# A change to a kernel

A Trainium2 kernel in Tile for eight cores. Each change is traced through the code before it is run; then its result is given, and at the end why.

## The inputs

From the reference program:

~~~python
D_MODEL = 1024
BATCH = 1
SEQ = 256
DEPTH = 2
DEC_BATCH = 1
DEC_SEQ = 256
PAST_LEN = 128
CHUNK = 128
A_GROUPS = 8
A_WIDTH = D_MODEL
A_GROUP_DIM = A_WIDTH // A_GROUPS
B_HEADS = 8
B_HEAD_DIM = D_MODEL // (2 * B_HEADS)
B_WIDTH = B_HEADS * 2 * B_HEAD_DIM
Q_BLOCK = 128
ATTN_SCALE = B_HEAD_DIM ** -0.5
N_BUCKETS = 32
MAX_DIST = 128
D_FF = 2816
CONV_W = 3
EPS = 1e-6
SPLITS = (A_WIDTH, 2 * A_WIDTH, 2 * A_WIDTH + B_WIDTH, 2 * A_WIDTH + 2 * B_WIDTH,
          2 * A_WIDTH + 3 * B_WIDTH, 2 * A_WIDTH + 3 * B_WIDTH + D_MODEL)
IN_COLS = 2 * A_WIDTH + 3 * B_WIDTH + 2 * D_MODEL
kernel_name = "hybrid_sgu_diffattn_encoder"
_drawn_inputs = setup_float32
def setup_float32(seed: int = 0) -> dict:
    key = jax.random.key(0)
    ks = jax.random.split(key, 20)
    f32 = jnp.float32
    nrm = lambda k, shape, scale: jax.random.normal(k, shape, f32) * scale
    return {
        "x_prompt": nrm(ks[0], (BATCH, SEQ, D_MODEL), 1.0),
        "x_sample": nrm(ks[1], (DEC_BATCH, DEC_SEQ, D_MODEL), 1.0),
        "rel_bias": nrm(ks[2], (N_BUCKETS, B_HEADS), 0.5),
        "g_mix": 1.0 + nrm(ks[3], (DEPTH, D_MODEL), 0.02),
        "w_in": nrm(ks[4], (DEPTH, D_MODEL, IN_COLS), D_MODEL ** -0.5),
        "sgu_g": 1.0 + nrm(ks[5], (DEPTH, A_WIDTH), 0.02),
        "sgu_w": nrm(ks[6], (DEPTH, A_GROUPS, CHUNK, CHUNK), 0.5 * CHUNK ** -0.5),
        "sgu_b": 1.0 + nrm(ks[7], (DEPTH, A_GROUPS, CHUNK), 0.1),
        "lam_qk": nrm(ks[8], (DEPTH, 4, B_HEAD_DIM), 0.1),
        "sub_g": 1.0 + nrm(ks[9], (DEPTH, 2 * B_HEAD_DIM), 0.02),
        "w_br": nrm(ks[10], (DEPTH, 2, A_WIDTH, D_MODEL), A_WIDTH ** -0.5),
        "w_out": nrm(ks[11], (DEPTH, D_MODEL, D_MODEL), D_MODEL ** -0.5),
        "g_ffn": 1.0 + nrm(ks[12], (DEPTH, D_MODEL), 0.02),
        "w_up": nrm(ks[13], (DEPTH, D_MODEL, 2 * D_FF), D_MODEL ** -0.5),
        "conv_w": nrm(ks[14], (DEPTH, CONV_W, 2 * D_FF), CONV_W ** -0.5),
        "conv_b": nrm(ks[15], (DEPTH, 2 * D_FF), 0.02),
        "w_down": nrm(ks[16], (DEPTH, D_FF, D_MODEL), D_FF ** -0.5),
        "g_final": 1.0 + nrm(ks[17], (D_MODEL,), 0.02),
    }
def setup_float32(seed=0):
    import zlib
    import numpy as np
    out = dict(_drawn_inputs(seed))
    spreads = {}
    factors = {'sgu_g': 8.0, 'sub_g': 5.281, 'g_ffn': 3.088, 'conv_b': 2.908, 'g_final': 2.869}
    for name, (base, spread) in spreads.items():
        noise = np.random.default_rng([zlib.crc32(name.encode()), seed]).standard_normal(out[name].shape)
        drawn = base * np.exp(spread * noise) if base else spread * noise
        out[name] = __import__('jax').numpy.asarray(drawn.astype(out[name].dtype))
    for name, factor in factors.items():
        out[name] = (out[name] * factor).astype(out[name].dtype)
    return out
def setup_inputs():
    return {k: jnp.asarray(v).astype(jnp.bfloat16) for k, v in setup_float32(0).items()}
~~~

## The kernel

This version passes the check below.

~~~python
import bisect
import math
from contextlib import ExitStack
import ml_dtypes
import numpy as np
import concourse.bass as bass
from concourse import mybir
ALL = [list(range(8))]
F32 = mybir.dt.float32
BF = mybir.dt.bfloat16
AF = mybir.ActivationFunctionType
OP = mybir.AluOpType
AX = mybir.AxisListType
C8 = ("core_a", "core_b", "hbm")
EPS = 1e-6
def input_shard_spec():
    return {
        "rel_bias": (None, C8),
        "sgu_g": (None, C8),
        "sgu_w": (None, C8, None, None),
        "sgu_b": (None, C8, None),
        "w_br": (None, None, None, C8),
        "w_out": (None, None, C8),
        "g_ffn": (None, C8),
        "w_down": (None, None, C8),
        "g_final": (C8,),
    }
def _bucket(rel):
    n = abs(rel)
    ret = 16 if rel > 0 else 0
    if n < 8:
        return ret + n
    for i, lim in enumerate((12, 16, 23, 32, 46, 64, 91)):
        if n < lim:
            return ret + 8 + i
    return ret + 15
def _tables():
    onehot = np.zeros((32, 511), np.float32)
    for j in range(511):
        onehot[_bucket(j - 255), j] = 1.0
    ident = np.eye(128, dtype=np.float32)
    both = np.concatenate([ident, ident[::-1]], axis=1)
    return onehot.astype(ml_dtypes.bfloat16), both.astype(ml_dtypes.bfloat16)
ENG = mybir.EngineType
MM = 0.131
class Op:
    def __init__(self, eng, dur, deps, fn, alloc, table, name):
        self.eng, self.dur, self.deps, self.fn = eng, dur, deps, fn
        self.alloc, self.table, self.name = alloc, table, name
        self.users, self.prio, self.start, self.end = [], 0.0, None, None
        self.last = None
        self.t = None
class Plan:
    LAT = {"PE": 0.2, "ACT": 0.16, "DVE": 0.1, "POOL": 0.08, "W": 0.75, "X": 0.45}
    BANKS = {"mm": 4, "at": 2, "sm": 2}
    def __init__(self):
        self.ops = []
    def add(self, eng, dur, deps, fn, alloc=None, table=None, name=""):
        deps = [d for d in deps if d is not None]
        op = Op(eng, dur, deps, fn, alloc, table, name)
        for d in deps:
            d.users.append(op)
        self.ops.append(op)
        return op
    def place(self):
        for op in reversed(self.ops):
            tail = max((u.prio for u in op.users), default=0.0)
            op.prio = op.dur + self.LAT[op.eng] + tail
        left = {op: len(op.deps) for op in self.ops}
        cand = [op for op in self.ops if not op.deps]
        free = dict.fromkeys(("PE", "ACT", "DVE", "POOL", "DMA"), 0.0)
        banks = {k: [0.0] * n for k, n in self.BANKS.items()}
        held = {}
        table = None
        order = []
        while cand:
            best = {}
            for op in cand:
                res = "DMA" if op.eng in "WX" else op.eng
                rdy = 0.0
                for d in op.deps:
                    same = d.eng == op.eng and op.eng == "PE"
                    rdy = max(rdy, d.end + (0.0 if same else self.LAT[d.eng]))
                if op.eng == "X":
                    rdy += 0.4
                elif op.eng == "W":
                    rdy += 1.4
                if op.alloc:
                    if not banks[op.alloc]:
                        continue
                    rdy = max(rdy, min(banks[op.alloc]))
                est = max(rdy, free[res])
                if op.table and table not in (None, op.table):
                    est += 1.0
                best.setdefault(res, []).append((est, op))
            if not best:
                raise RuntimeError("plan is stuck")
            res = min(best, key=lambda r: min(e for e, _ in best[r]))
            first = min(e for e, _ in best[res])
            est, op = max(((e, o) for e, o in best[res] if e <= first + 0.12), key=lambda eo: eo[1].prio)
            cand.remove(op)
            if op.alloc:
                b = banks[op.alloc]
                b.sort()
                i = max(bisect.bisect_right(b, est) - 1, 0)
                b.pop(i)
                held[op] = len(op.users)
            extra = 0.0
            if op.table:
                if table not in (None, op.table):
                    extra = 0.28
                table = op.table
            op.start = est
            op.end = est + op.dur + extra
            free[res] = op.end
            order.append(op)
            for d in set(op.deps):
                if d in held:
                    held[d] -= op.deps.count(d)
                    if held[d] == 0:
                        del held[d]
                        banks[d.alloc].append(max(u.end for u in d.users) + 0.15)
            for u in op.users:
                left[u] -= 1
                if left[u] == 0:
                    cand.append(u)
        assert len(order) == len(self.ops), "plan has a cycle"
        lead = {"W": 1.3, "X": 0.4}
        order.sort(key=lambda o: o.start - lead.get(o.eng, 0.0))
        return order
class Net:
    def __init__(self, tc, ins, outs, st):
        self.tc, self.nc, self.ins, self.outs = tc, tc.nc, ins, outs
        self.pool = st.enter_context(tc.tile_pool(name="keep", bufs=1))
        self.psum = st.enter_context(tc.tile_pool(name="psum", bufs=2, space=bass.MemoryType.PSUM))
        self.n = 0
        self.made = {}
        self.plan = Plan()
    def keep(self, shape, dt, name):
        return self.pool.tile(shape, dt, name=name)
    def tmp(self, shape, dt, name, bufs=1):
        return self.pool.tile(shape, dt, name=name, tag=name, bufs=bufs)
    def bank(self, tag, shape, dt=F32):
        return self.psum.tile(shape, dt, name=tag, tag=tag, bufs=Plan.BANKS[tag])
    def op(self, eng, dur, deps, fn, **kw):
        return self.plan.add(eng, dur, deps, fn, **kw)
    def load(self, dur, out, in_, deps=()):
        return self.op("W", dur, list(deps), lambda o: self.nc.sync.dma_start(out=out, in_=in_), name="load")
    def gather(self, dur, dst, src, deps):
        def go(o):
            cc = self.cc
            s = cc.sems[self.n]
            self.n += 1
            inc = cc.remote_dma_broadcast_einops(dst, src(), remote_sem=s, repeat="R p f -> S p R f")
            return cc.wait_inc(s, inc, acquire=[dst])
        return self.op("X", dur, deps, go, name="gather")
    def alloc(self):
        keep = self.keep
        mk = lambda sh, dt, nm: [keep(sh, dt, f"{nm}{b}") for b in range(2)]
        b0, b1, b2 = (mk([128, 8, 256], BF, f"ring{i}_") for i in range(3))
        self.ybuf, self.mbuf = [b0, b1], b2
        self.fbuf = [b0, b1, b2]
        self.xa = mk([128, 8, 256], BF, "xa")
        self.xb = mk([128, 8, 256], BF, "xb")
        self.xg0 = self.fin = self.xb
        self.ssa = [mk([128, 8, 2], F32, f"ssa{l}_") for l in range(2)]
        self.ssb = [mk([128, 8, 2], F32, f"ssb{l}_") for l in range(2)]
        self.ssv = [mk([128, 8, 2], F32, f"ssv{l}_") for l in range(2)]
        sh = []
        for g in (*self.fbuf, self.xa, self.xb, *self.ssa, *self.ssb, *self.ssv):
            sh += [t[:] for t in g]
        self.shared = sh
        self.x32 = mk([128, 256], F32, "x32_")
        self.qpad = mk([128, 2, 256], BF, "qpad")
        self.uppad = [[keep([128, 2, 258], BF, f"up{b}{i}") for i in range(3)] for b in range(2)]
        self.xtok = mk([128, 2, 1024], BF, "xtok")
        self.xown = mk([128, 2, 128], BF, "xown")
    def first_loads(self):
        nc, ins = self.nc, self.ins
        oh, ij = _tables()
        d_oh = nc.inline_tensor(oh, name="onehot_tab")
        d_ij = nc.inline_tensor(ij, name="ident_tab")
        self.oh_sb = self.keep([32, 511], BF, "oh")
        ij_sb = self.keep([128, 256], BF, "ij")
        self.ident, self.flip = ij_sb[:, 0:128], ij_sb[:, 128:256]
        self.g0 = self.keep([8, 128], BF, "g0row")
        names = ("x_prompt", "x_sample")
        xsrc = [ins[nm][0].rearrange("(c p) d -> p c d", p=128) for nm in names]
        def act(dur, out, in_):
            return self.op("W", dur, [], lambda o: nc.scalar.dma_start(out=out, in_=in_), name="first")
        self.l_x = [[None, None], [None, None]]
        self.l_x[0][0] = act(0.76, self.xtok[0][:, 0, :], xsrc[0][:, 0, :])
        self.l_ij = act(0.18, ij_sb[:], d_ij[:])
        self.l_x[0][1] = act(0.76, self.xtok[0][:, 1, :], xsrc[0][:, 1, :])
        self.l_g0 = act(0.02, self.g0[:], ins["g_mix"][0].rearrange("(k p) -> k p", p=128))
        for c in range(2):
            self.l_x[1][c] = act(0.76, self.xtok[1][:, c, :], xsrc[1][:, c, :])
        self.pid = pid = nc.sync.partition_id()
        self.weights(0)
        self.rb_sb = self.keep([32, 1], BF, "rbias")
        self.l_oh = [
            self.load(0.1, self.oh_sb[:], d_oh[:]),
            self.load(0.02, self.rb_sb[:], ins["rel_bias"][:, :]),
        ]
        own = bass.ds(pid * 128, 128)
        self.l_own = [self.load(0.36, self.xown[b][:], xsrc[b][:, :, own]) for b in range(2)]
        rows = self.rows = self.keep([8, 128], BF, "rows")
        self.l_rows = [
            self.load(0.01, rows[0:1, :], ins["g_mix"][1:2, own]),
            self.load(0.01, rows[1:3, :], ins["g_ffn"][:, :]),
            self.load(0.01, rows[3:5, :], ins["sgu_g"][:, :]),
            self.load(0.01, rows[5:7, :], ins["sub_g"][:, :]),
            self.load(0.01, rows[7:8, :], ins["g_final"][:].rearrange("(o c) -> o c", o=1)),
        ]
        self.crow = self.keep([16, 352], BF, "crow")
        self.l_crow = []
        for h in range(2):
            cols = bass.ds(pid * 352 + 2816 * h, 352)
            self.l_crow.append(
                self.load(0.01, self.crow[6 * h : 6 * h + 6, :], ins["conv_w"][:, :, cols].rearrange("l t c -> (l t) c"))
            )
            self.l_crow.append(self.load(0.01, self.crow[12 + 2 * h : 14 + 2 * h, :], ins["conv_b"][:, cols]))
        self.lamq = self.keep([128, 2, 4, 64], BF, "lamq")
        self.l_lam = self.load(
            0.36, self.lamq[:].rearrange("p l j d -> p (l j d)"),
            ins["lam_qk"][:, :, :].rearrange("l j d -> (l j d)").partition_broadcast(128),
        )
        self.sgub = self.keep([128, 2, 128], BF, "sgub")
        self.l_sgub = self.load(
            0.2, self.sgub[:].rearrange("p l t -> p (l t)"),
            ins["sgu_b"][:, 0, :].rearrange("l t -> (l t)").partition_broadcast(128),
        )
        self.sguw = self.keep([128, 2, 128], BF, "sguw")
        self.l_sguw = self.load(0.36, self.sguw[:], ins["sgu_w"][:, 0, :, :].rearrange("l t s -> t l s"))
        self.weights(1)
    def weights(self, l):
        keep, ins = self.keep, self.ins
        if l == 0:
            self.wv, self.wq, self.wbr, self.wo, self.wu, self.wd = [], [], [], [], [], []
            self.l_wv, self.l_wq, self.l_wbr, self.l_wo, self.l_wu, self.l_wd = [], [], [], [], [], []
        self.wv.append(keep([128, 8, 2, 128], BF, f"wv{l}"))
        self.wq.append([keep([128, 8, 128], BF, f"wq{l}_{j}") for j in range(5)])
        self.wbr.append(keep([128, 2, 8, 128], BF, f"wbr{l}"))
        self.wo.append(keep([128, 8, 128], BF, f"wo{l}"))
        self.wu.append(keep([128, 8, 2, 352], BF, f"wu{l}"))
        self.wd.append(keep([128, 8, 3, 128], BF, f"wd{l}"))
        src = ins["w_in"][l].rearrange("(k p) (j c) -> p k j c", p=128, c=1024)
        win = lambda dst, j: self.load(1.46, dst, src[:, :, j, bass.ds(self.pid * 128, 128)])
        self.l_wv.append([win(self.wv[l][:, :, i, :], j) for i, j in enumerate((1, 4))])
        self.l_wq.append([win(self.wq[l][i][:], j) for i, j in enumerate((2, 3, 0, 5, 6))])
        self.l_wbr.append([
            self.load(1.46, self.wbr[l][:, n, :, :], ins["w_br"][l, n].rearrange("(k p) c -> p k c", p=128))
            for n in range(2)
        ])
        self.l_wo.append(self.load(1.46, self.wo[l][:], ins["w_out"][l].rearrange("(k p) c -> p k c", p=128)))
        src2 = ins["w_up"][l].rearrange("(k p) (h c) -> p k h c", p=128, h=2)
        self.l_wu.append([
            self.load(1.0, self.wu[l][:, 4 * g : 4 * g + 4, h, :], src2[:, 4 * g : 4 * g + 4, h, bass.ds(self.pid * 352, 352)])
            for h in range(2) for g in range(2)
        ])
        src3 = ins["w_down"][l].rearrange("(r q) c -> q r c", q=352)
        self.l_wd.append([])
        for i in range(3):
            n = 128 if i < 2 else 96
            self.l_wd[l].append(self.load(1.46 * n / 128, self.wd[l][0:n, :, i, :], src3[128 * i : 128 * i + n, :, :]))
    def setup(self):
        nc, op = self.nc, self.op
        keep = self.keep
        self.ones = keep([128, 128], BF, "ones")
        nc.vector.memset(self.ones[:], 1.0)
        self.mhalf = keep([128, 2], F32, "mhalf")
        nc.gpsimd.memset(self.mhalf[:], -0.5)
        for b in range(2):
            nc.gpsimd.memset(self.qpad[b][:], 0.0)
            for i in range(3):
                nc.gpsimd.memset(self.uppad[b][i][:, :, 0:1], 0.0)
                nc.gpsimd.memset(self.uppad[b][i][:, :, 257:258], 0.0)
        self.g0c = keep([128, 8], F32, "g0c")
        self.cols = keep([128, 8], F32, "cols")
        self.conv = keep([128, 3, 16], F32, "convc")
        self.subg = keep([128, 2], F32, "subg")
        self.lam = keep([128, 2], F32, "lam")
        self.toep = keep([128, 384], BF, "toep")
        self.wst = keep([128, 2, 128], BF, "wst")
        hold = {}
        def tr(key, dst_shape, items):
            def go(o):
                hold[key] = self.bank("sm", dst_shape, BF)
                for dst, src, n in items(hold[key]):
                    r = nc.tensor.transpose(dst, src, self.ident[0:n, 0:n])
                return r
            return go
        p = op("PE", 0.1, [self.l_g0, self.l_ij], tr("g0", [128, 8], lambda t: [(t[:], self.g0[:], 8)]), alloc="sm")
        self.r_g0 = op("DVE", 0.1, [p], lambda o: nc.vector.tensor_copy(self.g0c[:], hold["g0"][:]))
        p = op("PE", 0.1, [*self.l_rows, self.l_ij], tr("rows", [128, 8], lambda t: [(t[:], self.rows[:], 8)]), alloc="sm")
        def cols(o):
            nc.vector.tensor_copy(self.cols[:], hold["rows"][:])
            for l in range(2):
                li = 0.8 - 0.6 * math.exp(-0.3 * l)
                r = nc.vector.tensor_scalar(
                    self.subg[:, l : l + 1], self.cols[:, 5 + l : 6 + l], 1.0 - li, None, op0=OP.mult
                )
            return r
        self.r_cols = op("DVE", 0.4, [p], cols)
        sizes = (128, 128, 96)
        p = op(
            "PE", 0.3, [*self.l_crow, self.l_ij],
            tr("conv", [128, 3, 16], lambda t: [
                (t[0:n, i, :], self.crow[:, 128 * i : 128 * i + n], 16) for i, n in enumerate(sizes)
            ]), alloc="sm",
        )
        def convc(o):
            for i, n in enumerate(sizes):
                r = nc.vector.tensor_copy(self.conv[0:n, i, :], hold["conv"][0:n, i, :])
            return r
        self.r_conv = op("DVE", 0.3, [p], convc)
        lexp = keep([128, 2, 2], F32, "lexp")
        lsum = keep([128, 4], F32, "lsum")
        def lam1(o):
            prod = keep([128, 2, 2, 64], F32, "lprod")
            nc.vector.tensor_tensor(prod[:], self.lamq[:, :, 0:4:2, :], self.lamq[:, :, 1:4:2, :], op=OP.mult)
            return nc.vector.tensor_reduce(lsum[:], prod[:].rearrange("p l j d -> p (l j) d"), axis=AX.X, op=OP.add)
        def lam2(o):
            for l in range(2):
                li = 0.8 - 0.6 * math.exp(-0.3 * l)
                d = keep([128, 1], F32, f"ld{l}")
                nc.vector.tensor_tensor(d[:], lexp[:, l, 1:2], lexp[:, l, 0:1], op=OP.subtract)
                r = nc.vector.tensor_scalar(self.lam[:, l : l + 1], d[:], -li, None, op0=OP.add)
            return r
        a = op("DVE", 0.8, [self.l_lam], lam1)
        a = op(
            "ACT", 0.2, [a],
            lambda o: nc.scalar.activation(lexp[:].rearrange("p l j -> p (l j)"), lsum[:], AF.Exp), table="exp",
        )
        self.r_lam = op("DVE", 0.5, [a], lam2)
        tb = keep([1, 512], BF, "tb")
        dt = nc.dram_tensor("bias_line", (1, 512), BF)
        def bias1(o):
            hold["b"] = self.bank("sm", [1, 511])
            return nc.tensor.matmul(hold["b"][:], self.rb_sb[:], self.oh_sb[:], start=True, stop=True)
        p = op("PE", 0.4, self.l_oh, bias1, alloc="sm")
        p = op("DVE", 0.6, [p], lambda o: nc.vector.tensor_copy(tb[:, 0:511], hold["b"][:]))
        p = self.load(0.02, dt[:, 0:511], tb[:, 0:511], [p])
        line = dt[:, :]
        self.r_toep = self.load(0.3, self.toep[:], bass.AP(line.tensor, 0, [[1, 128], [1, 384]]), [p])
        p = op(
            "PE", 0.2, [self.l_sguw, self.l_ij],
            tr("w", [128, 2, 128], lambda t: [(t[:, l, :], self.sguw[:, l, :], 128) for l in range(2)]), alloc="sm",
        )
        self.r_wst = op("DVE", 0.33, [p], lambda o: nc.vector.tensor_copy(self.wst[:], hold["w"][:]))
    def x_first(self, b):
        nc, op = self.nc, self.op
        xt = self.xtok[b]
        ss = self.tmp([128, 2], F32, f"ss0{b}")
        sq, xg = [], []
        for c in range(2):
            def square(o, c=c):
                junk = self.tmp([128, 1024], BF, "sqj")
                return nc.scalar.activation(junk[:], xt[:, c, :], AF.Square, accum_out=ss[:, c : c + 1])
            sq.append(op("ACT", 1.04, [self.l_x[b][c]], square))
            def flip(o, c=c):
                o.t = self.bank("mm", [128, 8, 128], BF)
                for k in range(8):
                    r = nc.tensor.transpose(o.t[:, k, :], xt[:, c, 128 * k : 128 * k + 128], self.ident)
                return r
            p = op("PE", 0.9, [self.l_x[b][c], self.l_ij], flip, alloc="mm")
            def scale(o, c=c, p=p):
                gb = self.g0c[:].unsqueeze(2).to_broadcast([128, 8, 128])
                return nc.vector.tensor_tensor(self.xg0[b][:, :, 128 * c : 128 * c + 128], p.t[:], gb, op=OP.mult)
            xg.append(op("DVE", 1.14, [p, self.r_g0], scale))
        def own(o):
            o.t = self.bank("mm", [128, 2, 128], BF)
            for c in range(2):
                r = nc.tensor.transpose(o.t[:, c, :], self.xown[b][:, c, :], self.ident)
            return r
        p = op("PE", 0.2, [self.l_own[b], self.l_ij], own, alloc="mm")
        x0 = op(
            "ACT", 0.28, [p],
            lambda o: nc.scalar.activation(self.x32[b][:].rearrange("p (c t) -> p c t", c=2), p.t[:], AF.Copy),
        )
        return dict(x=xg, ss=sq, ssap=ss, x32=x0)
    def power(self, deps, ms, name):
        r = self.tmp([128, 2], F32, name)
        o = self.op("POOL", 0.68, deps, lambda o: self.nc.gpsimd.tensor_tensor(r[:], ms[:], self.mhalf[:], op=OP.pow))
        return o, r
    def norm(self, b, key, deps, gathered, ssap=None, bcast=True):
        nc, op = self.nc, self.op
        ms = self.tmp([128, 2], F32, f"ms{b}{key}")
        def mean(o):
            s = ssap
            if s is None:
                s = self.tmp([128, 2], F32, f"s8{b}{key}")
                nc.vector.tensor_reduce(s[:], gathered[:].rearrange("p r c -> p c r"), axis=AX.X, op=OP.add)
            return nc.vector.tensor_scalar(ms[:], s[:], 1.0 / 1024, EPS, op0=OP.mult, op1=OP.add)
        o_ms = op("DVE", 0.28, deps, mean)
        o_r, r = self.power([o_ms], ms, f"r{b}{key}")
        if not bcast:
            return o_ms, ms, o_r, r, None, None
        dg = self.tmp([128, 2, 128], BF, f"dgr{b}")
        def diag(o):
            for c in range(2):
                i = nc.vector.tensor_scalar(dg[:, c, :], self.ident, r[:, c : c + 1], None, op0=OP.mult)
            return i
        o_d = op("DVE", 0.33, [o_r], diag)
        def spread(o):
            o.t = self.bank("sm", [128, 256])
            return nc.tensor.matmul(o.t[:], self.ones[:], dg[:].rearrange("p c t -> p (c t)"), start=True, stop=True)
        o_p = op("PE", MM, [o_d], spread, alloc="sm")
        rb = self.tmp([128, 256], F32, f"rb{b}{key}")
        o_rb = op("ACT", 0.264, [o_p], lambda o: nc.scalar.activation(rb[:], o_p.t[:], AF.Copy))
        return o_ms, ms, o_r, r, o_rb, rb
    def mms(self, deps, first, shape, items, tag="mm", parts=None):
        nc = self.nc
        def go(o):
            if first is None:
                o.t = self.bank(tag, shape)
            else:
                o.t = first.t
            for out, w, x, a, z in items(o.t):
                r = nc.tensor.matmul(out, w, x, start=a, stop=z)
            return r
        n = parts
        deps = list(deps) + ([first] if first is not None else [])
        return self.op("PE", n, deps, go, alloc=tag if first is None else None)
    def layer_mix(self, b, l, xin):
        nc, op = self.nc, self.op
        xg = self.xg0[b] if l == 0 else self.xb[b]
        xdeps = xin["x"]
        o_ms, ms, o_r, rt, o_rb, rb = self.norm(b, "m", xin["ss"], self.ssb[0][b], ssap=xin.get("ssap"))
        wv = self.wv[l]
        o_v = []
        for c in range(2):
            o_v.append(
                self.mms(
                    [*xdeps, *self.l_wv[l]], o_v[0] if o_v else None, [128, 2, 256],
                    lambda t, c=c: [
                        (t[:, c, :], xg[:, k, 128 * c : 128 * c + 128], wv[:, k, :, :].rearrange("p j c -> p (j c)"), k == 0, k == 7)
                        for k in range(8)
                    ], parts=8 * MM,
                )
            )
        ssv = self.tmp([128, 2], F32, f"ssvl{b}")
        vr = self.tmp([128, 2, 128], BF, f"vraw{b}")
        vb = self.tmp([128, 2, 128], BF, f"vb{b}")
        def squares(o):
            for c in range(2):
                junk = self.tmp([128, 128], BF, "sqv")
                r = nc.scalar.activation(junk[:], o_v[0].t[:, c, 0:128], AF.Square, accum_out=ssv[:, c : c + 1])
            return r
        o_sq = op("ACT", 0.5, o_v, squares)
        x_sv = self.gather(0.03, self.ssv[l][b][:], lambda: ssv[:], [o_sq])
        o_vr = op("DVE", 0.331, o_v, lambda o: nc.vector.tensor_copy(vr[:], o_v[0].t[:, :, 0:128]))
        def vscale(o):
            for c in range(2):
                r = nc.scalar.activation(vb[:, c, :], o_v[0].t[:, c, 128:256], AF.Copy, scale=rt[:, c : c + 1])
            return r
        o_vb = op("ACT", 0.5, [*o_v, o_r], vscale)
        def proj(js):
            first, outs = None, []
            for i, j in enumerate(js):
                o = self.mms(
                    [*xdeps, self.l_wq[l][j]], first, [128, 2, 256],
                    lambda t, i=i, j=j: [
                        (t[:, i, :], self.wq[l][j][:, k, :], xg[:, k, :], k == 0, k == 7) for k in range(8)
                    ], parts=8 * MM,
                )
                first = first or o
                outs.append(o)
            return outs
        o_qk = proj((0, 1))
        q, kk = self.qpad[b], self.tmp([128, 256], BF, f"kk{b}")
        def qscale(o):
            for m in range(2):
                sl = slice(64 * m, 64 * m + 64)
                r = nc.vector.scalar_tensor_tensor(
                    q[sl, m, :], o_qk[0].t[sl, 0, :], 0.125, rb[sl, :], op0=OP.mult, op1=OP.mult
                )
            return r
        o_q = op("DVE", 0.67, [o_qk[0], o_rb], qscale)
        o_k = op(
            "DVE", 0.335, [*o_qk, o_rb],
            lambda o: nc.vector.tensor_tensor(kk[:], o_qk[0].t[:, 1, :], rb[:], op=OP.mult),
        )
        o_u = proj((2,))
        u = self.tmp([128, 256], BF, f"u{b}")
        o_us = op(
            "DVE", 0.335, [*o_u, o_rb], lambda o: nc.vector.tensor_tensor(u[:], o_u[0].t[:, 0, :], rb[:], op=OP.mult)
        )
        o_g = proj((3, 4))
        gs = self.tmp([128, 2, 256], BF, f"gs{b}")
        tg = self.tmp([128, 2, 256], BF, f"tg{b}")
        o_gs = op(
            "DVE", 0.6, [*o_g, o_rb],
            lambda o: nc.vector.tensor_tensor(
                gs[:], o_g[0].t[:], rb[:].unsqueeze(1).to_broadcast([128, 2, 256]), op=OP.mult
            ),
        )
        o_tg = op("ACT", 0.52, [o_gs], lambda o: nc.scalar.activation(tg[:], gs[:], AF.Tanh, scale=0.5))
        mv = self.tmp([128, 2], F32, f"svm{b}")
        def vmean(o):
            e = self.tmp([128, 2], F32, f"sve{b}")
            s8 = self.tmp([128, 2], F32, f"sv8{b}")
            nc.vector.tensor_scalar(e[:], ms[:], EPS, None, op0=OP.mult)
            nc.vector.tensor_reduce(s8[:], self.ssv[l][b][:].rearrange("p r c -> p c r"), axis=AX.X, op=OP.add)
            return nc.vector.scalar_tensor_tensor(mv[:], s8[:], 1.0 / 1024, e[:], op0=OP.mult, op1=OP.add)
        o_mv = op("DVE", 0.4, [x_sv, o_ms], vmean)
        o_rv, rv = self.power([o_mv], mv, f"rv{b}")
        vn = self.tmp([128, 2, 128], BF, f"vn{b}")
        def vnorm(o):
            for c in range(2):
                r = nc.vector.tensor_scalar(vn[:, c, :], vr[:, c, :], rv[:, c : c + 1], None, op0=OP.mult)
            return r
        o_vn = op("DVE", 0.33, [o_rv, o_vr], vnorm)
        o_pm = self.mms(
            [o_vn, self.r_wst], None, [128, 2, 128],
            lambda t: [(t[:, c, :], vn[:, c, :], self.wst[:, l, :], True, True) for c in range(2)], tag="at", parts=MM,
        )
        st = self.tmp([128, 2, 128], BF, f"sgt{b}")
        o_st = op(
            "DVE", 0.396, [o_pm, self.r_cols, self.l_sgub],
            lambda o: nc.vector.scalar_tensor_tensor(
                st[:], o_pm.t[:], self.cols[:, 3 + l : 4 + l],
                self.sgub[:, l, :].unsqueeze(1).to_broadcast([128, 2, 128]), op0=OP.mult, op1=OP.add,
            ),
        )
        ya = self.tmp([128, 256], BF, f"yal{b}")
        o_ya = op(
            "DVE", 0.26, [o_st, o_us],
            lambda o: nc.vector.tensor_tensor(ya[:], st[:].rearrange("p c t -> p (c t)"), u[:], op=OP.mult),
        )
        x_ya = self.gather(1.46, self.ybuf[0][b][:], lambda: ya[:], [o_ya])
        o_e, o_dd, es, dds = [], [], [], []
        for blk in range(2):
            pl = self.mms(
                [o_q, o_k, self.r_toep], None, [128, 2, 256],
                lambda t, blk=blk: [
                    z for m in range(2) for z in (
                        (t[:, m, :], q[:, m, 128 * blk : 128 * blk + 128], kk[:], True, False),
                        (t[:, m, :], self.flip, self.toep[:, 128 * (1 - blk) : 128 * (1 - blk) + 256], False, True),
                    )
                ], tag="at", parts=4 * MM,
            )
            nm = self.tmp([128, 2], F32, f"nmax{b}{blk}")
            e = self.tmp([128, 2, 256], BF, f"e{b}{blk}")
            sm = self.tmp([128, 2], F32, f"esum{b}{blk}")
            dd = self.tmp([128, 2, 128], BF, f"dd{b}{blk}")
            o_m = op(
                "DVE", 0.6, [pl],
                lambda o, nm=nm, pl=pl: nc.vector.tensor_reduce(nm[:], pl.t[:], axis=AX.X, op=OP.max, negate=True),
            )
            def expo(o, nm=nm, pl=pl, e=e, sm=sm):
                for m in range(2):
                    r = nc.scalar.activation(
                        e[:, m, :], pl.t[:, m, :], AF.Exp, bias=nm[:, m : m + 1], accum_out=sm[:, m : m + 1]
                    )
                return r
            oe = op("ACT", 0.91, [o_m, pl], expo, table="exp")
            def diags(o, sm=sm, dd=dd, blk=blk):
                rs = self.tmp([128, 2], F32, f"ersum{b}{blk}")
                cl = self.tmp([128, 1], F32, f"cl{b}{blk}")
                nc.vector.reciprocal(rs[:], sm[:])
                nc.vector.tensor_scalar(cl[:], rs[:, 1:2], self.lam[:, l : l + 1], None, op0=OP.mult)
                nc.vector.tensor_scalar(dd[:, 0, :], self.ident, rs[:, 0:1], None, op0=OP.mult)
                return nc.vector.tensor_scalar(dd[:, 1, :], self.ident, cl[:], None, op0=OP.mult)
            o_dd.append(op("DVE", 0.75, [oe, self.r_lam], diags))
            o_e.append(oe)
            es.append(e)
            dds.append(dd)
        first, o_pa = None, []
        for blk in range(2):
            o = self.mms(
                [o_e[blk], o_dd[blk]], first, [128, 2, 256],
                lambda t, blk=blk: [
                    (t[:, kc, 128 * blk : 128 * blk + 128], es[blk][:, m, 128 * kc : 128 * kc + 128], dds[blk][:, m, :], m == 0, m == 1)
                    for kc in range(2) for m in range(2)
                ], tag="at", parts=2 * MM,
            )
            first = first or o
            o_pa.append(o)
        at = self.tmp([128, 2, 256], BF, f"attnT{b}")
        o_at = op("ACT", 0.48, o_pa, lambda o: nc.scalar.activation(at[:], o_pa[0].t[:], AF.Copy))
        o_po = self.mms(
            [o_at, o_vb], None, [128, 2, 128],
            lambda t: [
                (t[:, blk, :], at[:, kc, 128 * blk : 128 * blk + 128], vb[:, kc, :], kc == 0, kc == 1)
                for blk in range(2) for kc in range(2)
            ], tag="at", parts=2 * MM,
        )
        ob = self.tmp([128, 2, 128], BF, f"ob{b}")
        so = self.tmp([128, 2], F32, f"so{b}")
        mo = self.tmp([128, 2], F32, f"mo{b}")
        o_ob = op("DVE", 0.331, [o_po], lambda o: nc.vector.tensor_copy(ob[:], o_po.t[:]))
        def osq(o):
            for blk in range(2):
                junk = self.tmp([128, 128], BF, "sqo")
                r = nc.scalar.activation(junk[:], o_po.t[:, blk, :], AF.Square, accum_out=so[:, blk : blk + 1])
            return r
        o_os = op("ACT", 0.5, [o_po], osq)
        o_mo = op(
            "DVE", 0.07, [o_os],
            lambda o: nc.vector.tensor_scalar(mo[:], so[:], 1.0 / 128, EPS, op0=OP.mult, op1=OP.add),
        )
        o_ro, ro = self.power([o_mo], mo, f"ro{b}")
        dgo = self.tmp([128, 2, 128], BF, f"dgo{b}")
        def odiag(o):
            for blk in range(2):
                r = nc.vector.tensor_scalar(dgo[:, blk, :], self.ident, ro[:, blk : blk + 1], None, op0=OP.mult)
            return r
        o_dg = op("DVE", 0.33, [o_ro], odiag)
        o_pt = self.mms(
            [o_dg, o_ob], None, [128, 256],
            lambda t: [(t[:, 128 * c : 128 * c + 128], ob[:, c, :], dgo[:, c, :], True, True) for c in range(2)],
            tag="at", parts=MM,
        )
        yb = self.tmp([128, 256], BF, f"ybl{b}")
        o_yb = op(
            "ACT", 0.36, [o_pt, self.r_cols],
            lambda o: nc.scalar.activation(yb[:], o_pt.t[:], AF.Copy, scale=self.subg[:, l : l + 1]),
        )
        x_yb = self.gather(1.46, self.ybuf[1][b][:], lambda: yb[:], [o_yb])
        first, o_br = None, []
        for n, xd in enumerate((x_ya, x_yb)):
            o = self.mms(
                [xd, self.l_wbr[l][n]], first, [128, 2, 256],
                lambda t, n=n: [
                    (t[:, n, :], self.wbr[l][:, n, k, :], self.ybuf[n][b][:, k, :], k == 0, k == 7) for k in range(8)
                ], parts=8 * MM,
            )
            first = first or o
            o_br.append(o)
        m2 = self.tmp([128, 2, 256], BF, f"m2{b}")
        mg = self.tmp([128, 256], BF, f"mgl{b}")
        o_m2 = [
            op(
                "DVE", 0.396, [o_br[n], o_br[0], o_tg],
                lambda o, n=n: nc.vector.scalar_tensor_tensor(
                    m2[:, n, :], tg[:, n, :], 1.0, o_br[0].t[:, n, :], op0=OP.add, op1=OP.mult
                ),
            )
            for n in range(2)
        ]
        o_mg = op(
            "DVE", 0.2, o_m2, lambda o: nc.vector.tensor_tensor(mg[:], m2[:, 0, :], m2[:, 1, :], op=OP.add)
        )
        x_mg = self.gather(1.46, self.mbuf[b][:], lambda: mg[:], [o_mg])
        o_po2 = self.mms(
            [x_mg, self.l_wo[l]], None, [128, 256],
            lambda t: [(t[:], self.wo[l][:, k, :], self.mbuf[b][:, k, :], k == 0, k == 7) for k in range(8)],
            parts=8 * MM,
        )
        x = self.x32[b]
        o_x = op(
            "DVE", 0.396, [o_po2, xin["x32"]],
            lambda o: nc.vector.scalar_tensor_tensor(x[:], o_po2.t[:], 0.5, x[:], op0=OP.mult, op1=OP.add),
        )
        x_x, x_ss, _, _ = self.send_x(b, o_x, 1 + l, self.xa[b][:], self.ssa[l][b][:])
        return dict(x=[x_x], ss=[x_ss], x32=o_x)
    def send_x(self, b, o_x, gcol, dst, ssdst):
        nc, op = self.nc, self.op
        xs = self.tmp([128, 256], BF, f"xsend{b}")
        sq = self.tmp([128, 256], BF, f"xsq{b}")
        ssl = self.tmp([128, 2], F32, f"ssl{b}")
        o_xs = op(
            "ACT", 0.31, [o_x, self.r_cols],
            lambda o: nc.scalar.activation(xs[:], self.x32[b][:], AF.Copy, scale=self.cols[:, gcol : gcol + 1]),
        )
        x_x = None
        if dst is not None:
            x_x = self.gather(1.46, dst, lambda: xs[:], [o_xs])
        o_sq = op("ACT", 0.31, [o_x], lambda o: nc.scalar.activation(sq[:], self.x32[b][:], AF.Square))
        o_p = self.mms(
            [o_sq], None, [128, 2],
            lambda t: [
                (t[:, c : c + 1], sq[:, 128 * c : 128 * c + 128], self.ones[:, 0:1], True, True) for c in range(2)
            ], tag="sm", parts=0.1,
        )
        o_s = op("DVE", 0.07, [o_p], lambda o: nc.vector.tensor_copy(ssl[:], o_p.t[:]))
        x_ss = self.gather(0.03, ssdst, lambda: ssl[:], [o_s])
        return x_x, x_ss, o_xs, xs
    def layer_ffn(self, b, l, xin):
        nc, op = self.nc, self.op
        _, _, _, _, o_rb, rb = self.norm(b, "f", xin["ss"], self.ssa[l][b])
        xg = self.xa[b]
        x_f = []
        for i in range(3):
            n = 128 if i < 2 else 96
            first, o_u = None, []
            for h in range(2):
                o = self.mms(
                    [*xin["x"], *self.l_wu[l][2 * h : 2 * h + 2]], first, [128, 2, 256],
                    lambda t, h=h, i=i, n=n: [
                        (t[0:n, h, :], self.wu[l][:, k, h, 128 * i : 128 * i + n], xg[:, k, :], k == 0, k == 7)
                        for k in range(8)
                    ], parts=8 * MM,
                )
                first = first or o
                o_u.append(o)
            up = self.uppad[b][i]
            c1 = self.tmp([128, 2, 256], BF, f"cv{b}", 2)
            t0 = self.tmp([128, 2, 256], BF, f"t0{b}", 2)
            t2 = self.tmp([128, 2, 256], BF, f"t2{b}", 2)
            ge = self.tmp([128, 256], BF, f"ge{b}", 2)
            gf = self.tmp([128, 256], BF, f"gf{b}", 3)
            o_up = op(
                "DVE", 0.6, [*o_u, o_rb],
                lambda o, n=n, up=up, f=first: nc.vector.tensor_tensor(
                    up[0:n, :, 1:257], f.t[0:n], rb[0:n].unsqueeze(1).to_broadcast([n, 2, 256]), op=OP.mult
                ),
            )
            col = lambda j, n=n, i=i: self.conv[0:n, i, j : j + 1]
            def mid(o, n=n, up=up, c1=c1, col=col):
                for h in range(2):
                    r = nc.scalar.activation(
                        c1[0:n, h, :], up[0:n, h, 1:257], AF.Identity, scale=col(6 * h + 3 * l + 1), bias=col(12 + 2 * h + l)
                    )
                return r
            def taps(o, n=n, up=up, t0=t0, t2=t2, col=col):
                for h in range(2):
                    nc.vector.tensor_scalar(t0[0:n, h, :], up[0:n, h, 0:256], col(6 * h + 3 * l), None, op0=OP.mult)
                    nc.vector.tensor_scalar(t2[0:n, h, :], up[0:n, h, 2:258], col(6 * h + 3 * l + 2), None, op0=OP.mult)
                return nc.vector.tensor_tensor(t0[0:n], t0[0:n], t2[0:n], op=OP.add)
            o_mid = op("ACT", 0.62, [o_up, self.r_conv], mid)
            o_tap = op("DVE", 0.9, [o_up, self.r_conv], taps)
            o_cv = op(
                "DVE", 0.35, [o_mid, o_tap],
                lambda o, n=n, t0=t0, c1=c1: nc.vector.tensor_tensor(t0[0:n], t0[0:n], c1[0:n], op=OP.add),
            )
            o_ge = op(
                "ACT", 0.31, [o_cv],
                lambda o, n=n, t0=t0, ge=ge: nc.scalar.activation(ge[0:n], t0[0:n, 0, :], AF.Gelu_apprx_tanh),
                table="gelu",
            )
            o_gf = op(
                "DVE", 0.2, [o_ge],
                lambda o, n=n, t0=t0, ge=ge, gf=gf: nc.vector.tensor_tensor(gf[0:n], ge[0:n], t0[0:n, 1, :], op=OP.mult),
            )
            x_f.append(self.gather(1.46 * n / 128, self.fbuf[i][b][0:n], lambda n=n, gf=gf: gf[0:n], [o_gf]))
        first, o_d = None, []
        for i in range(3):
            n = 128 if i < 2 else 96
            o = self.mms(
                [x_f[i], self.l_wd[l][i]], first, [128, 256],
                lambda t, i=i, n=n: [
                    (t[:], self.wd[l][0:n, k, i, :], self.fbuf[i][b][0:n, k, :], i == 0 and k == 0, i == 2 and k == 7)
                    for k in range(8)
                ], parts=8 * MM,
            )
            if first is not None:
                o.deps.append(o_d[-1])
                o_d[-1].users.append(o)
            first = first or o
            o_d.append(o)
        x = self.x32[b]
        o_x = op(
            "DVE", 0.335, [*o_d, xin["x32"]],
            lambda o: nc.vector.tensor_tensor(x[:], o_d[0].t[:], x[:], op=OP.add),
        )
        if l == 0:
            x_x, x_ss, _, _ = self.send_x(b, o_x, 0, self.xb[b][:], self.ssb[l][b][:])
            return dict(x=[x_x], ss=[x_ss], x32=o_x)
        _, x_ss, o_xs, xs = self.send_x(b, o_x, 7, None, self.ssb[l][b][:])
        def flip(o):
            o.t = self.bank("mm", [128, 256], BF)
            for c in range(2):
                r = nc.tensor.transpose(o.t[:, 128 * c : 128 * c + 128], xs[:, 128 * c : 128 * c + 128], self.ident)
            return r
        o_t = op("PE", 0.2, [o_xs], flip, alloc="mm")
        xt = self.tmp([128, 256], BF, f"xfin{b}")
        o_xt = op("DVE", 0.331, [o_t], lambda o: nc.vector.tensor_copy(xt[:], o_t.t[:]))
        x_t = self.gather(1.46, self.fin[b][:], lambda: xt[:], [o_xt])
        _, _, o_r, r, _, _ = self.norm(b, "o", [x_ss], self.ssb[1][b], bcast=False)
        ov = self.outs[b][0].rearrange("(c p) d -> p c d", p=128)
        for c in range(2):
            ot = self.tmp([128, 8, 128], BF, f"ofin{b}{c}")
            def scale(o, c=c, ot=ot):
                src = self.fin[b][:, :, 128 * c : 128 * c + 128]
                if c == 0:
                    return nc.vector.tensor_scalar(ot[:], src, r[:, c : c + 1], None, op0=OP.mult)
                return nc.scalar.activation(ot[:], src, AF.Copy, scale=r[:, c : c + 1])
            o_s = op("DVE" if c == 0 else "ACT", 0.4 if c == 0 else 1.0, [x_t, o_r], scale)
            self.op(
                "W", 0.75, [o_s],
                lambda o, c=c, ot=ot: nc.sync.dma_start(out=ov[:, c, :], in_=ot[:].rearrange("p r d -> p (r d)")),
                name="store",
            )
        return None
    def emit(self):
        order = self.plan.place()
        tc = self.tc
        info = mybir.DependencyInfo(mybir.DependencyClass.Sync, mybir.DependencyReason.DATA)
        comp = sorted(
            (o for o in order if o.eng in ("PE", "DVE", "ACT")), key=lambda o: o.end
        )
        ends = [o.end for o in comp]
        for o in order:
            r = o.fn(o)
            o.last = r
            if o.eng == "W" and o.name == "load" and o.start > 14.0:
                i = bisect.bisect_right(ends, o.start - 1.4) - 1
                while i >= 0 and comp[i].last is None:
                    i -= 1
                if i >= 0:
                    tc.add_manual_dep(r.ins, comp[i].last.ins.name, info, reason="paced load")
def kernel(tc, ins, outs):
    with ExitStack() as st:
        net = Net(tc, ins, outs, st)
        net.alloc()
        net.first_loads()
        net.setup()
        for b in range(2):
            v = net.x_first(b)
            for l in range(2):
                v = net.layer_mix(b, l, v)
                v = net.layer_ffn(b, l, v)
        with tc.collective(replica_groups=ALL, shared_outs=net.shared, sems=46) as cc:
            net.cc = cc
            with tc.manual_schedule(engines={ENG.PE, ENG.DVE, ENG.Activation, ENG.Pool, ENG.SP}):
                net.emit()
~~~

## The check

Each version is built for the chip and then run in the instruction-level simulator with its race detector on. The run must end, and the outputs must be finite and agree with the reference within bounds. A version can fail by a data race, a semaphore race, a deadlock, NaN or inf, wrong values, a read of memory that it has not written, or a refusal by the build. The simulator fills memory that was never written with NaN and refuses most reads of bytes that still belong to an earlier tile. Tile gives a tile its slot at its first write; tiles of one tag take their slots in the order in which the code first writes them, while other ready work may be reordered; a deadlock over slots is found when the kernel is built.

## Change 1, to the kernel above

~~~diff
--- before.py
+++ after.py
@@ -22,7 +22,7 @@
         "w_br": (None, None, None, C8),
         "w_out": (None, None, C8),
         "g_ffn": (None, C8),
-        "w_down": (None, None, C8),
+        "w_down": (None, C8, None),
         "g_final": (C8,),
     }
 def _bucket(rel):
@@ -146,12 +146,13 @@
         return self.plan.add(eng, dur, deps, fn, **kw)
     def load(self, dur, out, in_, deps=()):
         return self.op("W", dur, list(deps), lambda o: self.nc.sync.dma_start(out=out, in_=in_), name="load")
-    def gather(self, dur, dst, src, deps):
+    def gather(self, dur, dst, src, deps, swap=False):
+        how = {"rearrange": "R p S f -> S p R f"} if swap else {"repeat": "R p f -> S p R f"}
         def go(o):
             cc = self.cc
             s = cc.sems[self.n]
             self.n += 1
-            inc = cc.remote_dma_broadcast_einops(dst, src(), remote_sem=s, repeat="R p f -> S p R f")
+            inc = cc.remote_dma_broadcast_einops(dst, src(), remote_sem=s, **how)
             return cc.wait_inc(s, inc, acquire=[dst])
         return self.op("X", dur, deps, go, name="gather")
     def alloc(self):
@@ -159,7 +160,7 @@
         mk = lambda sh, dt, nm: [keep(sh, dt, f"{nm}{b}") for b in range(2)]
         b0, b1, b2 = (mk([128, 8, 256], BF, f"ring{i}_") for i in range(3))
         self.ybuf, self.mbuf = [b0, b1], b2
-        self.fbuf = [b0, b1, b2]
+        self.fbuf = b0
         self.xa = mk([128, 8, 256], BF, "xa")
         self.xb = mk([128, 8, 256], BF, "xb")
         self.xg0 = self.fin = self.xb
@@ -167,13 +168,14 @@
         self.ssb = [mk([128, 8, 2], F32, f"ssb{l}_") for l in range(2)]
         self.ssv = [mk([128, 8, 2], F32, f"ssv{l}_") for l in range(2)]
         sh = []
-        for g in (*self.fbuf, self.xa, self.xb, *self.ssa, *self.ssb, *self.ssv):
+        for g in (*self.ybuf, self.mbuf, self.xa, self.xb, *self.ssa, *self.ssb, *self.ssv):
             sh += [t[:] for t in g]
         self.shared = sh
         self.x32 = mk([128, 256], F32, "x32_")
         self.qpad = mk([128, 2, 256], BF, "qpad")
         self.uppad = [[keep([128, 2, 258], BF, f"up{b}{i}") for i in range(3)] for b in range(2)]
         self.xtok = mk([128, 2, 1024], BF, "xtok")
+        self.part = [t[:].rearrange("p c (s f) -> p (c s) f", f=256) for t in self.xtok]
         self.xown = mk([128, 2, 128], BF, "xown")
     def first_loads(self):
         nc, ins = self.nc, self.ins
@@ -243,7 +245,7 @@
         self.wbr.append(keep([128, 2, 8, 128], BF, f"wbr{l}"))
         self.wo.append(keep([128, 8, 128], BF, f"wo{l}"))
         self.wu.append(keep([128, 8, 2, 352], BF, f"wu{l}"))
-        self.wd.append(keep([128, 8, 3, 128], BF, f"wd{l}"))
+        self.wd.append(keep([128, 3, 1024], BF, f"wd{l}"))
         src = ins["w_in"][l].rearrange("(k p) (j c) -> p k j c", p=128, c=1024)
         win = lambda dst, j: self.load(1.46, dst, src[:, :, j, bass.ds(self.pid * 128, 128)])
         self.l_wv.append([win(self.wv[l][:, :, i, :], j) for i, j in enumerate((1, 4))])
@@ -258,11 +260,10 @@
             self.load(1.0, self.wu[l][:, 4 * g : 4 * g + 4, h, :], src2[:, 4 * g : 4 * g + 4, h, bass.ds(self.pid * 352, 352)])
             for h in range(2) for g in range(2)
         ])
-        src3 = ins["w_down"][l].rearrange("(r q) c -> q r c", q=352)
         self.l_wd.append([])
         for i in range(3):
             n = 128 if i < 2 else 96
-            self.l_wd[l].append(self.load(1.46 * n / 128, self.wd[l][0:n, :, i, :], src3[128 * i : 128 * i + n, :, :]))
+            self.l_wd[l].append(self.load(0.73 * n / 128, self.wd[l][0:n, i, :], ins["w_down"][l][128 * i : 128 * i + n, :]))
     def setup(self):
         nc, op = self.nc, self.op
         keep = self.keep
@@ -681,7 +682,7 @@
         nc, op = self.nc, self.op
         _, _, _, _, o_rb, rb = self.norm(b, "f", xin["ss"], self.ssa[l][b])
         xg = self.xa[b]
-        x_f = []
+        gfs, o_gfs = [], []
         for i in range(3):
             n = 128 if i < 2 else 96
             first, o_u = None, []
@@ -696,10 +697,10 @@
                 first = first or o
                 o_u.append(o)
             up = self.uppad[b][i]
-            c1 = self.tmp([128, 2, 256], BF, f"cv{b}", 2)
-            t0 = self.tmp([128, 2, 256], BF, f"t0{b}", 2)
-            t2 = self.tmp([128, 2, 256], BF, f"t2{b}", 2)
-            ge = self.tmp([128, 256], BF, f"ge{b}", 2)
+            c1 = self.tmp([128, 2, 256], BF, f"cv{b}", 3)
+            t0 = self.tmp([128, 2, 256], BF, f"t0{b}", 3)
+            t2 = self.tmp([128, 2, 256], BF, f"t2{b}", 3)
+            ge = self.tmp([128, 256], BF, f"ge{b}", 3)
             gf = self.tmp([128, 256], BF, f"gf{b}", 3)
             o_up = op(
                 "DVE", 0.6, [*o_u, o_rb],
@@ -734,26 +735,31 @@
                 "DVE", 0.2, [o_ge],
                 lambda o, n=n, t0=t0, ge=ge, gf=gf: nc.vector.tensor_tensor(gf[0:n], ge[0:n], t0[0:n, 1, :], op=OP.mult),
             )
-            x_f.append(self.gather(1.46 * n / 128, self.fbuf[i][b][0:n], lambda n=n, gf=gf: gf[0:n], [o_gf]))
-        first, o_d = None, []
-        for i in range(3):
-            n = 128 if i < 2 else 96
-            o = self.mms(
-                [x_f[i], self.l_wd[l][i]], first, [128, 256],
-                lambda t, i=i, n=n: [
-                    (t[:], self.wd[l][0:n, k, i, :], self.fbuf[i][b][0:n, k, :], i == 0 and k == 0, i == 2 and k == 7)
-                    for k in range(8)
-                ], parts=8 * MM,
-            )
-            if first is not None:
-                o.deps.append(o_d[-1])
-                o_d[-1].users.append(o)
-            first = first or o
-            o_d.append(o)
+            gfs.append(gf)
+            o_gfs.append(o_gf)
+        part, o_ev = self.part[b], []
+        for j in range(4):
+            o_d = self.mms(
+                [*o_gfs, *self.l_wd[l]], None, [128, 2, 256],
+                lambda t, j=j: [
+                    (t[:, h, :], self.wd[l][0:n, i, 128 * (2 * j + h) : 128 * (2 * j + h) + 128], gfs[i][0:n], i == 0, i == 2)
+                    for h in range(2) for i, n in enumerate((128, 128, 96))
+                ], parts=6 * MM,
+            )
+            def evac(o, j=j, o_d=o_d):
+                if j % 2 == 0:
+                    return nc.scalar.activation(part[:, 2 * j : 2 * j + 2, :], o_d.t[:], AF.Copy)
+                return nc.vector.tensor_copy(part[:, 2 * j : 2 * j + 2, :], o_d.t[:])
+            o_ev.append(op("DVE" if j % 2 else "ACT", 0.6 if j % 2 else 0.5, [o_d], evac))
+        x_f = self.gather(1.46, self.fbuf[b][:], lambda: part, o_ev, swap=True)
+        o_d = self.mms(
+            [x_f, self.l_ij], None, [128, 256],
+            lambda t: [(t[:], self.ident, self.fbuf[b][:, k, :], k == 0, k == 7) for k in range(8)], parts=8 * MM,
+        )
         x = self.x32[b]
         o_x = op(
-            "DVE", 0.335, [*o_d, xin["x32"]],
-            lambda o: nc.vector.tensor_tensor(x[:], o_d[0].t[:], x[:], op=OP.add),
+            "DVE", 0.335, [o_d, xin["x32"]],
+            lambda o: nc.vector.tensor_tensor(x[:], o_d.t[:], x[:], op=OP.add),
         )
         if l == 0:
             x_x, x_ss, _, _ = self.send_x(b, o_x, 0, self.xb[b][:], self.ssb[l][b][:])
@@ -771,16 +777,16 @@
         _, _, o_r, r, _, _ = self.norm(b, "o", [x_ss], self.ssb[1][b], bcast=False)
         ov = self.outs[b][0].rearrange("(c p) d -> p c d", p=128)
         for c in range(2):
-            ot = self.tmp([128, 8, 128], BF, f"ofin{b}{c}")
+            ot = self.ybuf[1][b][:].rearrange("p r t -> p (r t)").rearrange("p (c r d) -> p c r d", c=2, d=128)[:, c]
             def scale(o, c=c, ot=ot):
                 src = self.fin[b][:, :, 128 * c : 128 * c + 128]
                 if c == 0:
-                    return nc.vector.tensor_scalar(ot[:], src, r[:, c : c + 1], None, op0=OP.mult)
-                return nc.scalar.activation(ot[:], src, AF.Copy, scale=r[:, c : c + 1])
+                    return nc.vector.tensor_scalar(ot, src, r[:, c : c + 1], None, op0=OP.mult)
+                return nc.scalar.activation(ot, src, AF.Copy, scale=r[:, c : c + 1])
             o_s = op("DVE" if c == 0 else "ACT", 0.4 if c == 0 else 1.0, [x_t, o_r], scale)
             self.op(
                 "W", 0.75, [o_s],
-                lambda o, c=c, ot=ot: nc.sync.dma_start(out=ov[:, c, :], in_=ot[:].rearrange("p r d -> p (r d)")),
+                lambda o, c=c, ot=ot: nc.sync.dma_start(out=ov[:, c, :], in_=ot.rearrange("p r d -> p (r d)")),
                 name="store",
             )
         return None
@@ -812,7 +818,7 @@
             for l in range(2):
                 v = net.layer_mix(b, l, v)
                 v = net.layer_ffn(b, l, v)
-        with tc.collective(replica_groups=ALL, shared_outs=net.shared, sems=46) as cc:
+        with tc.collective(replica_groups=ALL, shared_outs=net.shared, sems=38) as cc:
             net.cc = cc
             with tc.manual_schedule(engines={ENG.PE, ENG.DVE, ENG.Activation, ENG.Pool, ENG.SP}):
                 net.emit()
~~~

### Trace

1. The diff, in its order.
   - Shard spec: `"w_down": (None, C8, None)`, so a core holds [2, 352, 1024], formerly [2, 2816, 128].
   - `gather`: a `swap` flag chooses `"rearrange": "R p S f -> S p R f"`.
   - `alloc`: `fbuf = b0`; the shared list is built from `ybuf` and `mbuf`; `part` is a view of `xtok`.
   - `weights`: `wd` becomes [128, 3, 1024], with new loads.
   - `layer_ffn`: tags `cv`, `t0`, `t2`, `ge` go from 2 to 3 slots. The three gathers and 24 matmuls become four partial products (tag `mm`), four evacuations, one exchange and an identity sum.
   - Output: the `ofin` tiles become halves of `ybuf[1][b]`.
   - `sems` goes from 46 to 38.

2. Do the `w_down` rows match the local `gf` rows? `w_up` columns are `bass.ds(self.pid * 352, 352)` in each half, so core r holds hidden indices 352r to 352r+351. The row shard of 2816/8 = 352 gives the same indices, on the shard order that `w_out` and `xown` already need to agree on. The loads take rows 0:128, 128:256 and 256:352 into `wd[0:n, i, :]`. The reads are `wd[l][0:n, i, ...]` with n = 128, 128, 96, so partitions 96 to 127 of i = 2 are never read, neither in `wd` nor in `gfs[2][0:n]`. Rows agree.

3. The partial products. For j = 0, h = 0 the columns are 0:128; for j = 1, h = 1 they are 384:512; for j = 3, h = 1 they are 896:1024. The slice 2j+h is therefore the 128 model columns owned by core S = 2j+h. The stationary operand is [n, 128] bf16, the moving one [n, 256], the output [128, 256] fp32. Both operands start at partition 0.

4. Two groups share a 2 KiB bank; does the second start flag spoil the first? The comprehension runs h outside and i inside: h0 i0, i1, i2, then h1 i0, i1, i2. The Trainium skill's PSUM page says a first matmul clears the bits of the bank and not its data. The h0 group has had its last matmul by then and nothing accumulates on it later. Its data survive to the evacuation, so the interleaving that loses sums is absent.

5. Closures. `j` and `o_d` are bound as defaults in `evac`, and `j` in the matmul lambda; `i, n` are local to the comprehension. The lambda of `o_x` reads `o_d` late, when the name holds the identity-sum op, which is the intended one. `gfs` has three entries by emission. No stale binding appears.

6. Is `part` the right shape, and whose bytes does it overwrite? `xtok[b]` is [128, 2, 1024]; the rearrange gives (c s) = 2*4 = 8 by 256, contiguous at 4096 bytes. The evacuations write slices 0:2, 2:4, 4:6 and 6:8, alternating ACT and DVE, so all eight are written before the exchange, whose deps are `o_ev`. The older readers are `square` and `flip`. The squares feed `ss`, the flips feed `xg`, and both lie upstream of layer 0's mix output, hence of every evacuation. The tile is the same object, so Tile also sees the write after read. That order is closed.

7. At layer 1 the evacuations rewrite `part` while a layer 0 send might still read it. Core R's evacuation needs `x_x` of a later layer, which needs every receiver's `o_x`, hence its identity sum over the block received from R. Every layer 0 send has landed by then. The source access is also visible to Tile on an ordinary tile. No unordered pair results.

8. The exchange. Source R is [p, S, f] and destination S is [p, R, f]: [128, 8, 256] each. Destination S gets slice S from every R, which step 3 showed to be its columns. The identity sum adds k = 0..7 over R, start at 0 and stop at 7, into one [128, 256] fp32 bank. `l_ij` is among its deps. The builder's body of the `rearrange` form is not printed; the pattern's indices agree with the shapes.

9. Remote write after read on `b0`, now used by `ya` and by the exchange. Could a fast core write `fbuf[b]` while a slow core still reads `ybuf[0][b]` in `o_br`? The slow core's `mg` needs both `o_br` ops through `o_m2`, and the fast core's FFN input needs `x_mg` from every core. The order holds. In the reverse direction, a layer 1 `ya` write needs `x_x`, sent after each core's `o_x`, which follows its identity sum reading `fbuf[b]`. Also ordered. Batches use separate tiles.

10. The final output in `ybuf[1][b]`. The view gives c = 2, r = 8, d = 128, so half c covers elements 1024c to 1024c+1023 of 2048, disjoint. The last remote writer is layer 1's `yb`; its last local reader is `o_br[1]`, upstream of `x_t`. No remote write reaches `ybuf[1][b]` afterwards. The two output ops write their halves before the stores read them, by deps `[o_s]`. A shared buffer written by a local engine is no novelty in kind: `xb` is written by `scale` in `x_first`. Source and destination are bf16 in SBUF for DVE and ACT. Nothing stale is read.

11. Semaphores. The mix takes `ssv`, `ya`, `yb`, `mg` and two in `send_x`, six. The FFN now takes the exchange plus two: at layer 0 both `send_x` gathers, at layer 1 the statistics and `x_t`. That is 9 * 4 = 36, indices 0 to 35, against 38. The former count was 11 * 4 = 44 against 46, so the same two are spare. Each index serves one gather.

12. Slots and banks. `gf` has three slots, and all three tiles live until the fourth partial product of their layer; the next layer's first `gf` depends on that layer's result. With three slots `cv`, `t0`, `t2` and `ge` never reuse within a layer. In PSUM each partial product takes one of four `mm` banks and is freed by its own evacuation, which needs no bank. No hold-and-wait is added, and the emission order stays topological because starts follow dep ends by more than the lead that the sort takes off. Space: the 4 `ofin` tiles of 2 KiB go (−8 KiB); three tags gain 1 KiB and one gains 0.5 KiB, times two batches (+7 KiB). `wd` stays at 6144 bytes. The total falls.

13. Accuracy. Partials are rounded to bf16 before the sum, eight roundings of values smaller than the result, added in fp32. The relative error is about that of one bf16 rounding of the sum, similar to what `gf`, `xs` and `mg` already bring.

14. Weighing: no step ends in a fault. The riskiest new access is the exchange into `fbuf[b]`, which is `ybuf[0][b]`; the `mg` gather `x_mg = self.gather(1.46, self.mbuf[b][:], lambda: mg[:], [o_mg])` orders it after every core's `o_br`. The remaining doubt is the unprinted `rearrange` form. A pass is expected.

Verdict before the run: it passes the check (chance of passing: 85 in 100).

### Result

The version passed the check.

## Why change 1 passed

A near version deadlocked:

~~~text
concourse.bass_interp.DeadlockException: Deadlock detected!
Tile cv0_246 (needed by I-1096, InstActivation from kernel.py::714) is waiting for a slot of tag 'cv0' (without tag= or offset=, a tile's tag is its name) of pool 'keep' (bufs=2); all of that tag's slots are held by cv0_236, cv0_241.
Tile t00_247 (needed by I-1127, InstTensorScalarPtr from kernel.py::720) is waiting for a slot of tag 't00' (without tag= or offset=, a tile's tag is its name) of pool 'keep' (bufs=2); all of that tag's slots are held by t00_237, t00_242.
If the tiles on a line above must be live at the same time, raise bufs= for their tag or give some of them another tag.
[cut]
~~~

From that version to this one:

~~~diff
--- before.py
+++ after.py
@@ -698,8 +698,8 @@
                 o_u.append(o)
             up = self.uppad[b][i]
-            c1 = self.tmp([128, 2, 256], BF, f"cv{b}", 2)
-            t0 = self.tmp([128, 2, 256], BF, f"t0{b}", 2)
-            t2 = self.tmp([128, 2, 256], BF, f"t2{b}", 2)
-            ge = self.tmp([128, 256], BF, f"ge{b}", 2)
+            c1 = self.tmp([128, 2, 256], BF, f"cv{b}", 3)
+            t0 = self.tmp([128, 2, 256], BF, f"t0{b}", 3)
+            t2 = self.tmp([128, 2, 256], BF, f"t2{b}", 3)
+            ge = self.tmp([128, 256], BF, f"ge{b}", 3)
             gf = self.tmp([128, 256], BF, f"gf{b}", 3)
             o_up = op(
@@ -778,14 +778,14 @@
         ov = self.outs[b][0].rearrange("(c p) d -> p c d", p=128)
         for c in range(2):
-            ot = self.tmp([128, 8, 128], BF, f"ofin{b}{c}")
+            ot = self.ybuf[1][b][:].rearrange("p r t -> p (r t)").rearrange("p (c r d) -> p c r d", c=2, d=128)[:, c]
             def scale(o, c=c, ot=ot):
                 src = self.fin[b][:, :, 128 * c : 128 * c + 128]
                 if c == 0:
-                    return nc.vector.tensor_scalar(ot[:], src, r[:, c : c + 1], None, op0=OP.mult)
-                return nc.scalar.activation(ot[:], src, AF.Copy, scale=r[:, c : c + 1])
+                    return nc.vector.tensor_scalar(ot, src, r[:, c : c + 1], None, op0=OP.mult)
+                return nc.scalar.activation(ot, src, AF.Copy, scale=r[:, c : c + 1])
             o_s = op("DVE" if c == 0 else "ACT", 0.4 if c == 0 else 1.0, [x_t, o_r], scale)
             self.op(
                 "W", 0.75, [o_s],
-                lambda o, c=c, ot=ot: nc.sync.dma_start(out=ov[:, c, :], in_=ot[:].rearrange("p r d -> p (r d)")),
+                lambda o, c=c, ot=ot: nc.sync.dma_start(out=ov[:, c, :], in_=ot.rearrange("p r d -> p (r d)")),
                 name="store",
             )
~~~

The place most easily broken is the slot supply in `layer_ffn`. Each trip holds a `cv` and a `t0` tile, and `place()` models PSUM banks but no SBUF tags. The passing version asks for `f"cv{b}", 3` and `f"t0{b}", 3` (likewise `t2`, `ge`), one slot per trip, so no trip waits for another trip of its layer to release one.

The near version's message shows what those lines prevent: `cv0_246` and `t00_247` wait while `cv0_236`, `cv0_241` and `t00_237`, `t00_242` hold both slots. Only a third trip's `mid` and `taps` fit that. Likely `taps` of trip 2 stood before `o_cv` of trips 0 and 1 on DVE. Those are the ops that free `cv` and lead, through `ge` and `gf`, to freeing `t0`.

Two slots sufficed before change 1, most likely because chained down matmuls made earlier trips urgent. `o_cv` of trip 0 led `o_cv` of trip 2 by about 2 × (1.048 + 0.2) + 0.365 = 2.86, and `o_cv` of trip 1 led that of trip 2 by about 1.248 + 0.365 = 1.61. `taps` leads its own `o_cv` by only 0.9 + 0.1 = 1.0. Now all trips share one sink, so `taps` of trip 2 outranks both. The rule comes from the message: tiles live at once need that many slots. That order is read from the code, not run.

On a chip. No chip run of this version is shown, and a pass in the simulator leaves that open.

The trace in hindsight. The forecast was right. Step 12 decided it: "With three slots `cv`, `t0`, `t2` and `ge` never reuse within a layer" closes the risk that the near version met, though step 14 ranks the exchange as riskier and no step says why two slots had sufficed.

Recounted: 9 × 4 = 36 collectives against 38 slots, 44 against 46 before; the three tags of 1024 bytes and one of 512 add 7 KiB over two batches; `wd` stays at 6144 bytes.

Step 8 rested on the unprinted `rearrange` form, and step 13 on a guess about the size of the partials. The pass settles the first for the simulator and these inputs. Of the second it shows only that the outputs stayed within bounds: "values smaller than the result" need not hold for an element whose partials cancel.

To carry over. When a change joins loop trips that formerly fed separate, chained consumers, recompute the plan's priorities and count how many trips' temporaries can be live together against each tag's `bufs`, because this planner tracks PSUM banks only.
